# A change to a kernel

A Trainium2 kernel in raw Bass. Each change is traced through the code before it is run; then its result is given, and at the end why.

## The inputs

From the reference program:

~~~python
D_MODEL = 2048
BATCH = 1
SEQ = 256
DEPTH = 1
HEAD_DIM = 128
N_HEADS_DIFF = 6
N_HEADS_MOBA = 4
N_HEADS_DIL = 6
N_SELF_HEADS = N_HEADS_DIFF + N_HEADS_MOBA + N_HEADS_DIL
W_DIFF = N_HEADS_DIFF * HEAD_DIM
W_MOBA = N_HEADS_MOBA * HEAD_DIM
W_DIL = N_HEADS_DIL * HEAD_DIM
MIX_WIDTH = W_DIFF + W_MOBA + W_DIL
DIFF_QK_DIM = HEAD_DIM // 2
Q_BLOCK = 128
MOBA_BLOCK = 256
MOBA_TOPK = 3
MOBA_Q_CHUNK = 64
DIL_PAIRS = ((128, 1), (512, 4), (2048, 16))
DIL_BLOCK = 128
N_BUCKETS = 32
REL_MAX_DIST = 2048
N_MEM = 256
N_MEM_HEADS = 4
MEM_WIDTH = N_MEM_HEADS * HEAD_DIM
D_FF = 5632
CONV_WIDTH = 3
NORM_EPS = 1e-6
NEG_INF = -1e30
MIX_WIDTH_2 = D_MODEL
NSA_HEADS = 8
NSA_KV_HEADS = 2
HEAD_DIM_2 = MIX_WIDTH_2 // 2 // NSA_HEADS
NSA_WIDTH = NSA_HEADS * HEAD_DIM_2
GQA_GROUP = NSA_HEADS // NSA_KV_HEADS
KV_WIDTH = NSA_KV_HEADS * HEAD_DIM_2
ROPE_DIM = HEAD_DIM_2 // 4
ROPE_THETA = 500000.0
CMP_LEN = 32
CMP_STRIDE = 16
CMP_HIDDEN = 2 * HEAD_DIM_2
SEL_LEN = 64
def setup_inputs(seed=0):
    out = dict(first_inputs(seed))
    for name, value in second_inputs(seed + 1).items():
        if name != "x":
            out[name + "_2"] = value
    return out
def setup_inputs(seed=0):
    import zlib
    import numpy as np
    out = dict(_drawn_inputs(seed))
    spreads = {}
    factors = {'g_mix': 2.874,
     'diff_subln': 4.049,
     'g_cross': 8.0,
     'g_mem': 8.0,
     'g_ffn': 3.803,
     'conv_b': 8.0,
     'ff1_pre_g_2': 4.503,
     'ff1_post_g_2': 6.37,
     'mix_pre_g_2': 3.498,
     'mix_post_g_2': 13.6,
     'cmp_pos_k_2': 8.0,
     'nsa_gate_b_2': 50.085,
     'conv_b_2': 3.144,
     'rg_b_a_2': 54.164,
     'rg_b_i_2': 40.398,
     'attn_out_g_2': 27.918,
     'rec_out_g_2': 27.885,
     'ff2_pre_g_2': 22.925,
     'ff2_post_g_2': 37.391,
     'ple_pre_g_2': 34.612,
     'ple_post_g_2': 25.516,
     'cmp_pos_v_2': 6.571}
    for name, (base, spread) in spreads.items():
        noise = np.random.default_rng([zlib.crc32(name.encode()), seed]).standard_normal(out[name].shape)
        drawn = base * np.exp(spread * noise) if base else spread * noise
        out[name] = __import__('jax').numpy.asarray(drawn.astype(out[name].dtype))
    for name, factor in factors.items():
        out[name] = (out[name] * factor).astype(out[name].dtype)
    return out
~~~

## The kernel

This version passes the check below. Parts that the changes do not touch are left out, as marked.

~~~python
import math
from contextlib import ExitStack
import numpy as np
import concourse.bass as bass
from concourse import mybir
F32 = mybir.dt.float32
F32R = mybir.dt.float32r
I32 = mybir.dt.int32
ALU = mybir.AluOpType
ACT = mybir.ActivationFunctionType
AX_X = mybir.AxisListType.X
P = 128
# ... lines 13 to 16 left out
FC = FF // P
# ... lines 18 to 38 left out
PHASES = [("w_in", 5, 8), ("w_in_b", 7, 8), ("w_out", 4, 8), ("w_ckv", 2, 8), ("w_cq", 1, 8), ("w_co", 4, 2),
          ("up", 22, 8), ("down", 4, 22), ("ff1_up", 22, 8), ("ff1_down", 4, 22),
          ("in_c", 1, 8), ("nsa", 9, 0), ("wo_a", 4, 4), ("wo_r", 4, 4),
          ("ff2_up", 22, 8), ("ff2_down", 4, 22), ("ple_gate", 4, 8), ("ple_proj", 4, 1)]
PH = {}
_u = _c = 0
for _name, _cbs, _upc in PHASES:
    PH[_name] = dict(name=_name, u0=_u, c0=_c, cbs=_cbs, upc=_upc)
# ... lines 47 to 144 left out
def program(nc, a, out):
    with ExitStack() as ctx:
# ... lines 147 to 165 left out
        HR = sb("HR", "h", [P, FC, 2, T], F32R)
# ... lines 167 to 171 left out
        S = sb("S", "s", [P, 2688])
# ... lines 173 to 177 left out
        acc = ctx.enter_context(nc.psum_tensor("acc", [P, 8, 512], F32))
# ... lines 179 to 183 left out
        t1_full, acc_free = sem("t1_full"), sem("acc_free")
# ... lines 185 to 227 left out
        def bank_of(g):
            return 4 * ((g + 1) % 2) if g < PH["in_c"]["c0"] else 4 * (g % 2)
        def t1_count(g):
            return g + 1 - (0 if g < 5 else 11 if g < 76 else 28)
        def stat_bank(ph):
            return (bank_of(ph["c0"]) + 4) % 8 + 3
# ... lines 234 to 242 left out
        NORMS = ["mix", "mem", "cross", "ffn", "final", "ff1_pre", "ff1_post", "mix_pre",
                 "attn", "rec", "mix_post", "ff2_pre", "ff2_post", "ple_pre", "ple_post"]
# ... lines 245 to 249 left out
        SRC = {n: 4 * i for i, n in enumerate(["ffn", "final", "ff1_pre", "mix_pre", "ff2_pre",
# ... lines 251 to 270 left out
        maps_of = [[m for m, (pp, _) in enumerate(maps) if pp == p] for p in range(16)]
# ... lines 272 to 305 left out
        T1R = sb("T1R", "t1", [P, 4, T], F32R)
        T2R = sb("T2R", "t2", [P, 4, T], F32R)
        XCH = [(T1R if c < 4 else T2R)[:, c % 4, :] for c in range(8)]
        XCL = [HR[:, c // 2, c % 2, :] for c in XC_LO]
        XC = HFc[:, OF + 8:OF + 16, :]
        LA = HFc[:, ZX:ZX + 8, :]
        IX = HF[:, CBR + 1616:CBR + 3664].rearrange("p (c t) -> p c t", t=T)
        A_ = OPF[:, 0:2048].rearrange("p (c t) -> p c t", t=T)
        SPC = [8, 16, 24, 32, 48]
        NSUM = [16, 40]
        block = ctx.enter_context(nc.Block())
        @block.sync
        def _(sp):
            def load_x(g):
                sp.dma_start(X[:, 4 * g:4 * g + 4, :], a["x"].rearrange("(c p) t -> p c t", p=P)[:, 4 * g:4 * g + 4, :])\
                  .then_inc(x_in[g], 16)
            def load(u, more, src):
                if u >= SLOTS:
                    sp.wait_ge(lo_done, more + (u - SLOTS + 1))
                s = u % SLOTS
                w = src.shape[-1]
                sp.dma_start(raw[:, s, :].rearrange("p (k n) -> p k n", n=w), src).then_inc(raw_full[s], 16)
            def stream(name, col, weight, rows=256, width=NB):
                ph = PH[name]
                def block(c, i):
                    for u in range(ph["upc"]):
                        w, first = weight(c), col(c, i)
                        if name == "w_in" and c == 0 and u < 4:
                            load_x(u)
                        src = w[u * rows:(u + 1) * rows, bass.ds(first, width)]
                        load(ph["u0"] + c * ph["upc"] + u, i * (2 * ph["upc"]),
                             src.rearrange("(k p) n -> p k n", p=P))
                run_blocks(sp, ph, block, peel=1 if name == "w_in" else 0)
            def plain(w, first=0):
                return (lambda c, i: i * (2 * NB) + (c * NB + first)), (lambda c: w)
            def pairs(g, u, first_u=0):
                return ((lambda c, i: i * NB + ((c // 2) * NB + (first_u if c % 2 else 0))),
                        (lambda c: u if c % 2 else g))
            stream("w_in", *plain(a["w_in"]))
            for s in range(56):
                cb, r = LATE_COLS[s // 8], s % 8
                load(PH["w_in_b"]["u0"] + s, 0,
                     a["w_in"][256 * r:256 * r + 256, NB * cb:NB * cb + NB].rearrange("(k p) n -> p k n", p=P))
            for s, (c, r) in enumerate(OUT_UNITS):
                load(PH["w_out"]["u0"] + s, 0,
                     a["w_out"][256 * r:256 * r + 256, NB * c:NB * c + NB].rearrange("(k p) n -> p k n", p=P))
            stream("w_ckv", *plain(a["w_ckv"]))
            stream("w_cq", *plain(a["w_cq"]))
            stream("w_co", *plain(a["w_co"]))
            stream("up", *pairs(a["w_up"], a["w_up"], FF))
            stream("down", *plain(a["w_down"]))
            stream("ff1_up", *pairs(a["ff1_w_gate_2"], a["ff1_w_up_2"]))
            stream("ff1_down", *plain(a["ff1_w_down_2"]))
            stream("in_c", *plain(a["w_in_2"], 1024))
            for s, unit in enumerate(STAGE):
                if unit[0] == "w":
                    _, _, col, u = unit
                    src = a["w_in_2"][256 * u:256 * u + 256, col:col + NB].rearrange("(k p) n -> p k n", p=P)
                elif unit[0] == "c":
                    src = a[("cmp_k_w1_2", "cmp_v_w1_2")[unit[1]]][512 * unit[2]:512 * unit[2] + 512, :]\
                        .rearrange("(l p) n -> p l n", p=P)
                elif unit[0] == "g":
                    src = a["w_in_2"][1024 * unit[1]:1024 * unit[1] + 1024, 2560:2560 + P].rearrange("(k p) n -> p k n", p=P)
                else:
                    src = a[("rg_w_a_2", "rg_w_i_2")[unit[1]]].rearrange("h i j -> i h j")
                load(PH["nsa"]["u0"] + s, 0, src)
            for name, row in (("wo_a", 0), ("wo_r", 1024)):
                for n in range(16):
                    c, u = n // 4, n % 4
                    load(PH[name]["u0"] + n, 0,
                         a["w_out_2"][row + 256 * u:row + 256 * u + 256, NB * c:NB * c + NB]
                         .rearrange("(k p) n -> p k n", p=P))
            stream("ff2_up", *pairs(a["ff2_w_gate_2"], a["ff2_w_up_2"]))
            stream("ff2_down", *plain(a["ff2_w_down_2"]))
            stream("ple_gate", *plain(a["w_ple_gate_2"]))
            stream("ple_proj", *plain(a["w_ple_proj_2"]))
            for g in range(4):
                sp.wait_ge(out_done, g + 1)
                sp.dma_start(out.rearrange("(c p) t -> p c t", p=P)[:, 4 * g:4 * g + 4, :],
                             X[:, 4 * g:4 * g + 4, :]).then_inc(out_stored, 16)
            sp.wait_ge(out_stored, 16 * 4)
        @block.tensor
        def _(pe):
            def stat(name, src, bank=7):
                pe.wait_ge(colsum_ready, N[name] + 1)
                pe.wait_ge(ones_set, 1)
# ... lines 392 to 397 stand in the diff
                chunks = 1024 // width
                def block(c, i):
                    g = ph["c0"] + c
                    if g == 1:
                        pe.wait_ge(rt_sb, 1)
                    if g >= 2:
                        pe.wait_ge(acc_free, i * 2 + (g - 1))
                    b = bank_of(g)
                    for u in range(ph["upc"]):
                        n = ph["u0"] + c * ph["upc"] + u
                        s = n % SLOTS
                        ready(u)
                        pe.wait_ge(lo_done, i * (2 * ph["upc"]) + (n + 1))
                        for k in range(chunks):
                            x = opr(chunks * u + k)
                            last = u == ph["upc"] - 1 and k == chunks - 1
                            first = u == 0 and k == 0
                            for t in range(tiles):
                                col = k * width + t * P
                                if t % 2 == 0 or first:
                                    pe.matmul(acc[:, b + t, :], wh[:, s, col:col + P], x,
                                              start=first, stop=False)
                                mm = pe.matmul(acc[:, b + t, 0:T], wl[:, s, col:col + P], x[:, 0, :],
                                               start=False, stop=last and t % 2 == 0)
                                if t % 2 == 1 and not first:
                                    mm = pe.matmul(acc[:, b + t, :], wh[:, s, col:col + P], x,
                                                   start=False, stop=last)
                        mm.then_inc(units_used, 1)
                    if norm and isinstance(i, int) and c == 0:
                        stat(norm, colsum, bank=stat_bank(ph))
                    if after:
                        after(c)
                run_blocks(pe, ph, block, peel=2 if after else 1 if norm else 0)
            def from_op(first, per_unit=2):
                return (lambda k: OPR[:, k, :, :]), (lambda u: pe.wait_ge(xs_lo, first + per_unit * (u + 1)))
            pe.wait_ge(tab_loaded, 48)
            pe.matmul(acc[0:16, 2, :], HF[0:32, 0:16], HF[0:32, 512:1024], start=True, stop=True).then_inc(rt_ps, 1)
            gemm("w_in", *from_op(XS["mix"]), norm="mix")
            pe.wait_ge(cst_loaded, 16)
            def unit(n, g, ks, first, last):
                s = n % SLOTS
                pe.wait_ge(lo_done, n + 1)
                for k in range(2):
                    for t in range(4):
                        col = k * NB + t * P
                        dst, w_hi, w_lo = shared_tile(g, t), wh[:, s, col:col + P], wl[:, s, col:col + P]
                        pe.matmul(dst, w_hi, ks[k][:, 0, :], start=first and k == 0 and t % 2 == 0, stop=False,
                                  skip_group_check=True)
                        pe.matmul(dst, w_hi, ks[k][:, 1, :], start=False, stop=False, skip_group_check=True)
                        mm = pe.matmul(dst, w_lo, ks[k][:, 0, :], start=False, stop=last and k == 1,
                                       skip_group_check=True)
                mm.then_inc(units_used, 1)
            def scores(p):
                h = HEADS[p]
                pe.wait_ge(a_q, p + 1)
                if p == 6:
                    pe.wait_ge(d_var, 3)
                for m in maps_of[p]:
                    if m >= 2:
                        pe.wait_ge(a_sb, m if p >= 6 else m - 1)
                    lo, hi = (64 * maps[m][1], 64 * maps[m][1] + 64) if h < 6 else (0, P)
                    q, k, b = Qrev[p % 2], HFc[:, KC[h], :], score_bank(m)
                    pe.matmul(acc[:, b, 0:256], q[lo:hi, 0:P], k[lo:hi, :], start=True, stop=True)
                    pe.matmul(acc[:, b, 256:384], q[lo:hi, P:T], k[lo:hi, 0:P],
                              start=True, stop=True).then_inc(a_s, 1)
                if 1 <= p < 6:
                    pe.wait_ge(a_pt, p)
                if p >= 1:
                    pe.wait_ge(v_nat, p)
                for kt in range(2):
                    mm = pe.transpose(turned_v(p)[:, kt * P:(kt + 1) * P],
                                      HFc[:, VC[h], kt * P:(kt + 1) * P], ident[:, :])
                mm.then_inc(v_tp, 1)
            def turn(p):
                pe.wait_ge(a_pn, p + 1)
                if p >= 1:
                    pe.wait_ge(a_pt, p)
                if p < 6:
                    pe.wait_ge(v_nat, p + 1)
                pe.transpose(acc[:, 6, 0:P], Pn[:, 0:P], ident[:, :])
# ... lines 478 to 489 left out
                          start=False, stop=True).then_inc(a_o, 1)
            def attention(step):
                p = place_of(step, lambda p: LAG[p] + 1)
                if p is not None:
                    values(p)
                p = place_of(step, lambda p: LAG[p])
                if p is not None:
                    turn(p)
                p = place_of(step, lambda p: 0)
                if p is not None:
                    scores(p)
                if step in (28, 31, 34):
                    j = (step - 28) // 3
                    pe.wait_ge(d_sq, j + 1)
                    pe.matmul(acc[:, 4 + j, :], ones[:, :], HF[:, DSQ + 512 * j:DSQ + 512 * (j + 1)],
                              start=True, stop=True).then_inc(d_ps, 1)
            for s in range(56):
                g, u = PH["w_in_b"]["c0"] + s // 8, s % 8
                if u == 0:
                    pe.wait_ge(acc_free, g - 1)
                unit(PH["w_in_b"]["u0"] + s, g, [OPR[:, 2 * u + k, :, :] for k in range(2)], u == 0, u == 7)
                attention(s)
            for s, (c, r) in enumerate(OUT_UNITS):
                g = PH["w_out"]["c0"] + c
                first, last = s in (0, 6, 16, 24), s in (13, 15, 23, 31)
                if first:
                    pe.wait_ge(acc_free, g - 1)
                pe.wait_ge(xs_lo, XS["attn1"] + (13 if r in (3, 4) else 9 if r >= 5 else 3))
                unit(PH["w_out"]["u0"] + s, g, [HR[:, OUT_AT[2 * r + k], :, :] for k in range(2)], first, last)
                attention(56 + s)
                if s == 25:
                    stat("mem", colsum)
            gemm("w_ckv", lambda k: OPR[:, k, :, :], lambda u: pe.wait_ge(xs_lo, XS["mem"] + 16))
            gemm("w_cq", lambda k: HR[:, k, :, :], lambda u: pe.wait_ge(xs_lo, XS["cross"] + 2 * (u + 1)))
            pe.wait_ge(acc_free, PH["w_cq"]["c0"])
            stat("cross", colsum, bank=stat_bank(PH["w_cq"]))
            pe.wait_ge(proj_out, 8)
            for n in range(2):
                for j in range(4):
                    h, kt = (4 * n + j) // 2, j % 2
                    mm = pe.transpose(acc[:, 6 + n, j * P:(j + 1) * P],
                                      HFc[:, MKV + 4 + h, kt * P:(kt + 1) * P], ident[:, :])
                mm.then_inc(m_vtp, 1)
            mv = HF[:, MV:MV + 1024].rearrange("p (h t d) -> p h t d", h=4, t=2)
            Pm = [S[:, 0:512], S[:, 512:1024]]
            PTm = [S[:, 1024:1536], S[:, 1536:2048]]
            def m_scores(h):
                if h >= 2:
                    pe.wait_ge(m_p, h - 1)
                for t in range(2):
                    mm = pe.matmul(acc[:, h % 2, t * T:(t + 1) * T], HFc[:, MQ + h, t * P:(t + 1) * P],
                                   HFc[:, MKV + h, :], start=True, stop=True)
                mm.then_inc(m_s, 1)
            def m_turn(h):
                pe.wait_ge(m_pn, h + 1)
                if h >= 2:
                    pe.wait_ge(m_pt, h - 1)
                for kt in range(2):
                    for t in range(2):
                        mm = pe.transpose(acc[:, 2 + h % 2, kt * T + t * P:kt * T + (t + 1) * P],
                                          Pm[h % 2][:, t * T + kt * P:t * T + (kt + 1) * P], ident[:, :])
                mm.then_inc(m_tp, 1)
            def m_values(h):
                pe.wait_ge(m_pt, h + 1)
                if h >= 2:
                    pe.wait_ge(xs_lo, XS["catt"] + h - 1)
                for kt in range(2):
                    mm = pe.matmul(acc[:, 4 + h % 2, 0:T], mv[:, h, kt, :], PTm[h % 2][:, kt * T:(kt + 1) * T],
                                   start=(kt == 0), stop=(kt == 1))
                mm.then_inc(m_o, 1)
            pe.wait_ge(m_vnat, 2)
            m_scores(0)
            for h in range(4):
                if h + 1 < 4:
                    m_scores(h + 1)
                m_turn(h)
                m_values(h)
            pe.wait_ge(xs_lo, XS["catt"] + 4)
            gemm("w_co", *from_op(XS["catt"]))
            def from_hidden(f):
# ... lines 570 to 579 stand in the diff
            vcn = HF[0:NCMP, NC + 30:NC + 286].rearrange("p (g d) -> p g d", g=2)
            vsw = HF[:, NV:NV + 1024].rearrange("p (b g t d) -> p b g t d", b=2, g=2, t=2)
            swap = HF[0:32, OF * T:OF * T + 32]
            def gate_unit(n, g, u):
                s = n % SLOTS
                pe.wait_ge(lo_done, n + 1)
                for k in range(8):
                    x, first, last = OPR[:, 8 * u + k, :, :], u == 0 and k == 0, u == 1 and k == 7
                    w_hi, w_lo, dst = wh[:, s, k * P:(k + 1) * P], wl[:, s, k * P:(k + 1) * P], shared_tile(g, 0)
                    pe.matmul(dst, w_hi, x[:, 0, :], start=first, stop=False, skip_group_check=True)
                    pe.matmul(dst, w_hi, x[:, 1, :], start=False, stop=False, skip_group_check=True)
                    mm = pe.matmul(dst, w_lo, x[:, 0, :], start=False, stop=last, skip_group_check=True)
                mm.then_inc(units_used, 1)
            def cmp_unit(n, c, u):
                s = n % SLOTS
                if u == 0:
                    pe.wait_ge(cb_lo, 2 - c)
                pe.wait_ge(lo_done, n + 1)
                for k in range(4):
                    l = 4 * u + k
                    bh = CBRT[:, 2 * c, l * 30:l * 30 + P]
                    bl = CBRT[:, 2 * c + 1, l * 30:l * 30 + P]
                    w_h, w_l = wh[:, s, k * T:(k + 1) * T], wl[:, s, k * T:(k + 1) * T]
                    pe.matmul(acc[:, 4 + c, 0:T], bh, w_h, start=(l == 0), stop=False)
                    pe.matmul(acc[:, 4 + c, 0:T], bl, w_h, start=False, stop=False)
                    mm = pe.matmul(acc[:, 4 + c, 0:T], bh, w_l, start=False, stop=(l == 31))
                mm.then_inc(units_used, 1)
            def gate_pairs(n, r):
                s = n % SLOTS
                pe.wait_ge(xc_lo, 8)
                pe.wait_ge(lo_done, n + 1)
                for j in range(4):
                    q = 4 * r + j
                    if q == 0:
                        pe.wait_ge(acc_free, g0 + 8)
                        pe.wait_ge(rope_rd, 7)
                    if q >= 3:
                        pe.wait_ge(r_sig, q - 2)
                    for t in range(2):
                        h = 2 * j + t
                        dst = acc[:, RG_BANKS[q], t * T:(t + 1) * T]
                        w_hi, w_lo = wh[:, s, h * P:(h + 1) * P], wl[:, s, h * P:(h + 1) * P]
                        pe.matmul(dst, w_hi, XCH[h], start=(t == 0), stop=False, skip_group_check=True)
                        pe.matmul(dst, w_hi, XCL[h], start=False, stop=False, skip_group_check=True)
                        mm = pe.matmul(dst, w_lo, XCH[h], start=False, stop=True, skip_group_check=True)
                    if j < 3:
                        mm.then_inc(r_ps, 1)
                mm.then_inc(units_used, 1)
            def n_scores(h):
                g = h // 4
                if h == 0:
                    pe.wait_ge(c_kv, 1)
                    pe.wait_ge(v_nat, 18)
                pe.wait_ge(rope_done, 5 if h < 4 else 6 if h < 6 else 7)
                if h >= 1:
                    pe.wait_ge(n_pt, h)
                q = HFc[:, h, :]
                for br, kc in ((0, 12 + g), (1, 16 + g)):
                    pe.matmul(acc[:, 4 + br, 0:P], q[:, 0:P], HFc[:, kc, 0:P], start=True, stop=True)
                    pe.matmul(acc[:, 4 + br, P:3 * P], q[:, P:T], HFc[:, kc, :], start=True, stop=True)
                for t in range(2):
                    mm = pe.matmul(acc[:, 4, 384 + NCMP * t:384 + NCMP * (t + 1)], q[:, t * P:(t + 1) * P],
                                   kTc[:, NCMP * g:NCMP * (g + 1)], start=True, stop=True)
                mm.then_inc(n_s, 1)
            def n_turn(h):
                pn = nsa_p[h % 2]
                pe.wait_ge(n_pn, h + 1)
                for br in range(2):
                    o = 416 * br
                    pe.transpose(acc[:, 4 + br, 0:P], pn[:, o:o + P], ident[:, :])
                    pe.transpose(acc[:, 4 + br, P:2 * P], pn[:, o + P:o + 2 * P], ident[:, :])
                    pe.transpose(acc[:, 4 + br, 2 * P:3 * P], pn[:, o + 2 * P:o + 3 * P], ident[:, :])
                for t in range(2):
                    mm = pe.transpose(acc[0:NCMP, 4 + t, 3 * P:4 * P],
                                      pn[:, 384 + NCMP * t:384 + NCMP * (t + 1)], ident[:, :])
                mm.then_inc(n_tp, 1)
            ptt = HF[:, NPT:NPT + 768].rearrange("p (b n) -> p b n", b=2)
            ptc = HF[0:NCMP, NPT + 768:NPT + 1024]
            def n_values(h):
                g = h // 4
# ... lines 660 to 669 left out
            def rope(step):
                if step in TURNS_OF_ROPE:
# ... lines 672 to 675 left out
                    else:
                        pe.wait_ge(acc_free, g0 + (0, 1, 1, 2, 3, 4, 4)[j])
# ... lines 678 to 688 left out
            def turn_values(b):
                if b == 0:
                    pe.wait_ge(rope_rd, 4)
                else:
                    pe.wait_ge(v_nat, 17)
                    pe.wait_ge(acc_free, g0 + 3)
                for j in range(4):
                    g, kt = j // 2, j % 2
                    mm = pe.transpose(acc[:, 7, j * P:(j + 1) * P],
                                      HFc[:, 14 + 4 * b + g, kt * P:(kt + 1) * P], ident[:, :])
                mm.then_inc(v_tp, 1)
            def compressed(step):
                if step == 47:
                    pe.wait_ge(v_nat, 18)
                    pe.wait_ge(c_gelu, 2)
                    for c in range(2):
                        for j in range(2):
                            mm = pe.transpose(acc[:, 7, (2 * c + j) * 30:(2 * c + j + 1) * 30],
                                              CHID[c][:, j * P:(j + 1) * P], ident[0:30, 0:30])
                    mm.then_inc(c_tp, 1)
                if step == 48:
                    pe.wait_ge(c_tps, 1)
                    pe.wait_ge(w2_loaded, 32)
                    for j in range(2):
                        pe.matmul(acc[:, 7, 0:30], W2[0][:, j * P:(j + 1) * P], CHIDT[:, 0, j, :],
                                  start=(j == 0), stop=(j == 1))
                    for g in range(2):
                        for j in range(2):
                            mm = pe.matmul(acc[0:NCMP, 7, P + g * P:P + (g + 1) * P],
                                           CHIDT[:, 1, j, NCMP * g:NCMP * (g + 1)],
                                           W2[1][:, j * P:(j + 1) * P], start=(j == 0), stop=(j == 1))
                    mm.then_inc(c_out, 1)
            for s, item in enumerate(STAGE):
                n = n0 + s
                if item[0] == "w":
                    _, e, _, u = item
                    first, last = u == (4 if e == 8 else 0), u == (3 if e == 8 else 7)
                    if first:
                        pe.wait_ge(acc_free, g0 + e - 1)
                    unit(n, g0 + e, [OPR[:, 2 * u + k, :, :] for k in range(2)], first, last)
                elif item[0] == "c":
                    cmp_unit(n, item[1], item[2])
                elif item[0] == "g":
                    if item[1] == 0:
                        pe.wait_ge(acc_free, g0 + 3)
                    gate_unit(n, g0 + 4, item[1])
                else:
                    gate_pairs(n, item[1])
                rope(s)
                if s in (25, 38):
                    turn_values((25, 38).index(s))
                compressed(s)
                if s == 50:
                    pe.wait_ge(c_kv, 1)
                    pe.wait_ge(gt_sig, 1)
                    for t in range(2):
                        mm = pe.transpose(acc[:, 7, 24 * t:24 * t + 24], HFc[0:24, ZG, t * P:(t + 1) * P],
                                          ident[0:24, 0:24])
                    mm.then_inc(gt_tp, 1)
                if s - 4 in NSTART:
                    n_values(NSTART.index(s - 4))
                if s - 3 in NSTART:
                    n_turn(NSTART.index(s - 3))
                if s in NSTART:
                    n_scores(NSTART.index(s))
            for n in range(16):
                c, u = n // 4, n % 4
                if u == 0:
                    pe.wait_ge(acc_free, PH["wo_a"]["c0"] + c - 1)
                pe.wait_ge(xs_lo, XS["nsa"] + 2 * u + 2)
                unit(PH["wo_a"]["u0"] + n, PH["wo_a"]["c0"] + c, [OPR[:, 8 + 2 * u + k, :, :] for k in range(2)],
                     u == 0, u == 3)
                if n == 1:
                    stat("attn", colsum)
            for n in range(16):
                c, u = n // 4, n % 4
                if u == 0:
                    pe.wait_ge(acc_free, PH["wo_r"]["c0"] + c - 1)
                pe.wait_ge(xs_lo, XS["nsa"] + 8 + 2 * u + 2)
                unit(PH["wo_r"]["u0"] + n, PH["wo_r"]["c0"] + c, [OPR[:, 2 * u + k, :, :] for k in range(2)],
# ... lines 769 to 778 stand in the diff
        @block.scalar
        def _(act):
            act.dma_start(vec[:, :], a["vec"]).then_inc(vec_loaded, 16)
            act.dma_start(SM[0:24, 56:57], a["gate_b"]).then_inc(gb_loaded, 16)
            act.dma_start(ident[:, :], a["cst"][:, 0:P]).then_inc(cst_loaded, 16)
            act.dma_start(HF[0:32, 0:16], a["table"]).then_inc(tab_loaded, 16)
            act.dma_start(HF[0:32, 512:1024], a["onehot"]).then_inc(tab_loaded, 16)
            act.dma_start(HF[0:16, 1024:1536], a["diag"]).then_inc(tab_loaded, 16)
            act.dma_start(T2[:, 0, :], a["lam"].rearrange("a n -> (a n)").partition_broadcast(P))\
               .then_inc(lam_loaded, 16)
            def split(u, i, upc=0):
                s = u % SLOTS
                act.wait_ge(raw_full[s], i * (2 * upc * 16 // SLOTS) + 16 * (u // SLOTS + 1))
                if u >= SLOTS:
                    act.wait_ge(units_used, i * (2 * upc) + (u - SLOTS + 1))
                act.activation(wh[:, s, :], raw[:, s, :], ACT.Copy).then_inc(hi_done, 1)
            def splits(ph, c, i, first=0, end=None):
                for u in range(first, end or ph["upc"]):
                    n = ph["u0"] + c * ph["upc"] + u + LEAD
                    if n < UNITS:
                        split(n, i, ph["upc"])
            def take(ph, c, i, tiles=4, used=None):
                g = ph["c0"] + c
                if used is None:
                    act.wait_ge(units_used, i * (2 * ph["upc"]) + (ph["u0"] + (c + 1) * ph["upc"]))
                else:
                    act.wait_ge(units_used, used)
                if g >= 1:
                    act.wait_ge(acc_free, i * 2 + g)
                b = bank_of(g)
                act.activation(T1[:, 0:tiles, :], acc[:, b:b + tiles, T:2 * T], ACT.Copy).then_inc(t1_full, 1)
            def gemm(name, after=lambda c, i: None, tiles=4, norm=None):
                ph = PH[name]
                def block(c, i):
                    if norm and isinstance(i, int) and c == 0:
                        std(norm)
                    else:
                        splits(ph, c, i)
                    take(ph, c, i, tiles)
                    after(c, i)
                run_blocks(act, ph, block, peel=1 if norm else 0)
            def std(name, dst=RSTD, factor=1.0):
                act.wait_ge(inv_ready, N[name] + 1)
                act.activation(dst[:, :], S[:, 2304:2304 + T], ACT.Sqrt, scale=factor * factor)\
                   .then_inc(rstd_ready, 1)
            def prep(src, gain, dst, norm=None, ph=None, sq=None):
                for c in range(DC):
                    if ph and c >= 6 and c % 2 == 0:
                        split(ph["u0"] + LEAD + c // 2 - 3, 0)
                    if norm == "cross" and c % 4 == 0:
                        act.wait_ge(acc_free, PH["w_out"]["c0"] + c // 4 + 1)
                    elif norm and c % 4 == 0:
                        act.wait_ge(ssq_src, SRC[norm] + c // 4 + 1)
                    act.activation(dst(c), src(c), ACT.Copy, scale=v(gain, c)).then_inc(xs_hi, 1)
                if ph:
                    for u in range(DC // 2 - 3, ph["upc"]):
                        split(ph["u0"] + LEAD + u, 0)
                        if sq:
                            square(sq, u - (DC // 2 - 3))
                    if sq:
                        square(sq, 3)
            def square(name, g):
                if g == 3:
                    act.wait_ge(sq_added, 3 * PRE[name] + 2)
                act.activation(SQ_AT[g], X[:, 4 * g:4 * g + 4, :].rearrange("p c t -> p (c t)"), ACT.Square)\
                   .then_inc(sq_done, 1)
            act.wait_ge(vec_loaded, 16)
            for u in range(DC // 2):
                if u % 2 == 0:
                    act.wait_ge(x_in[u // 2], 16)
                for c in (2 * u, 2 * u + 1):
                    act.activation(OPR[:, c, 0, :], X[:, c, :], ACT.Copy, scale=v("g_mix", c)).then_inc(xs_hi, 1)
                split(u, 0)
            act.wait_ge(rt_sb, 1)
            act.dma_start(rtab_dram.ap(), HF[0:16, 1536:2048]).then_inc(rt_out, 16)
            for u in range(DC // 2, DC // 2 + LEAD):
                split(u, 0)
                square("mix", u - DC // 2)
            act.wait_ge(lam_sum, 1)
            act.activation(SM[:, LAMS + 2:LAMS + 4], SM[:, LAMS:LAMS + 2], ACT.Exp).then_inc(lam_exp, 1)
# ... lines 859 to 866 left out
            def q_rev(p):
# ... lines 868 to 870 left out
                elif p == 6:
                    act.wait_ge(acc_free, PH["w_in_b"]["c0"] + 5)
                elif p == 12:
                    act.wait_ge(acc_free, PH["w_in_b"]["c0"] + 7)
# ... lines 875 to 893 left out
            def o_hi(p):
# ... lines 895 to 899 left out
                else:
                    act.activation(HR[:, OUT_AT[h], 0, :], src, ACT.Copy).then_inc(xs_hi, 1)
            def attention(step):
# ... lines 903 to 917 left out
                for j in range(3):
# ... lines 919 to 922 left out
                    if step == 32 + 3 * j:
                        act.wait_ge(d_mix, j + 1)
                        act.activation(HR[:, 2 * j:2 * j + 2, 0, :], sq.rearrange("p (c t) -> p c t", t=T), ACT.Copy)\
# ... lines 926 to 944 left out
            prep(lambda c: X[:, c, :], "g_cross", lambda c: HR[:, c, 0, :], "cross", PH["w_ckv"], "cross")
# ... lines 946 to 971 left out
            def ff_up(name, f, conv, norm):
                ph = PH[name]
                def pair(j, i):
# ... lines 975 to 997 left out
                    act.activation(HR[:, bass.ds(i * 4 + 4 * j, 4), 0, :], T2[:, :, :], ACT.Copy).then_inc(hid_hi, 1)
# ... lines 999 to 1003 left out
            std("final")
            prep(lambda c: X[:, c, :], "ff1_pre_g_2", lambda c: OPR[:, c, 0, :], "ff1_pre", PH["ff1_up"], "ff1_pre")
            ff_up("ff1_up", 1, False, "ff1_pre")
            gemm("ff1_down")
            std("ff1_post", factor=0.5)
            prep(lambda c: X[:, c, :], "mix_pre_g_2", lambda c: OPR[:, c, 0, :], "mix_pre", PH["in_c"], "mix_pre")
# ... lines 1010 to 1012 left out
            gemm("in_c", norm="mix_pre")
            n0, g0 = PH["nsa"]["u0"], PH["nsa"]["c0"]
# ... lines 1015 to 1051 left out
            for s in range(84):
# ... lines 1053 to 1075 left out
                if s == 49:
                    act.wait_ge(gb_loaded, 16)
                    act.wait_ge(acc_free, g0 + 5)
# ... lines 1079 to 1086 left out
                if s in CONV0:
                    act.wait_ge(acc_free, g0 + (6 if s < 60 else 7))
# ... lines 1089 to 1134 left out
            std("mix_post")
            prep(lambda c: X[:, c, :], "ff2_pre_g_2", lambda c: OPR[:, c, 0, :], "ff2_pre", PH["ff2_up"], "ff2_pre")
            ff_up("ff2_up", 2, False, "ff2_pre")
            gemm("ff2_down")
            std("ff2_post", factor=0.5)
            prep(lambda c: X[:, c, :], "ple_pre_g_2", lambda c: OPR[:, c, 0, :], "ple_pre", PH["ple_gate"], "ple_pre")
# ... lines 1141 to 1143 left out
            act.activation(HR[:, 8:10, 0, :], HF[:, 12288:12800].rearrange("p (c t) -> p c t", t=T),
# ... lines 1145 to 1149 left out
            gemm("ple_gate", gate_after, norm="ple_pre")
# ... lines 1151 to 1153 left out
        def _(dve):
# ... lines 1155 to 1167 left out
            def collect(ph, c, i, dst, tiles=4):
                g = ph["c0"] + c
                dve.wait_ge(t1_full, i * 2 + t1_count(g))
                b = bank_of(g)
                dve.tensor_tensor(dst, acc[:, b:b + tiles, 0:T], T1[:, 0:tiles, :], ALU.add).then_inc(acc_free, 1)
            def collected(ph, c, i):
                dve.wait_ge(acc_free, i * 2 + (ph["c0"] + c + 1))
            def gemm(name, evac, norm=None):
                ph = PH[name]
                def block(c, i):
                    if norm and isinstance(i, int) and c == 0:
                        fold(norm)
                        rstd(norm, bank=stat_bank(ph))
# ... lines 1181 to 1216 left out
            def rstd(name, width=D, bank=7, wait=True):
# ... lines 1218 to 1220 left out
                dve.tensor_scalar(var, acc[:, bank, 0:T], 1.0 / width, EPS, ALU.mult, ALU.add).then_inc(var_ready, 1)
# ... lines 1222 to 1326 left out
            def o_lo(p):
                if p >= 6:
                    at = OUT_AT[HEADS[p]]
                    dve.wait_ge(xs_hi, XS["attn1"] + 3 + p - 5)
                    dve.tensor_tensor(HR[:, at, 1, :], acc[:, 7, 0:T][:, ::-1],
                                      HR[:, at, 0, :].bitcast(F32), ALU.subtract).then_inc(xs_lo, 1)
            def sub_norm(step):
                for j in range(3):
# ... lines 1335 to 1347 left out
                    if step == 33 + 3 * j:
                        dve.wait_ge(xs_hi, XS["attn1"] + j + 1)
                        dve.tensor_tensor(HR[:, 2 * j:2 * j + 2, 1, :], sq.rearrange("p (c t) -> p c t", t=T),
                                          HR[:, 2 * j:2 * j + 2, 0, :].bitcast(F32), ALU.subtract).then_inc(xs_lo, 1)
            def evac_in(e):
                g, cb = PH["w_in_b"]["c0"] + e, LATE_COLS[e]
                dve.wait_ge(units_used, PH["w_in_b"]["u0"] + 8 * e + 8)
                dve.tensor_tensor(HFc[:, 4 * cb:4 * cb + 4, :], shared_tiles(g), bc(RSTD[:, :], 4), ALU.mult)\
                   .then_inc(acc_free, 1)
            def evac_out(c, s):
                dve.wait_ge(units_used, PH["w_out"]["u0"] + s + 1)
                x = X[:, 4 * c:4 * c + 4, :]
                dve.tensor_tensor(x, shared_tiles(PH["w_out"]["c0"] + c), x, ALU.add).then_inc(acc_free, 1)
# ... lines 1361 to 1390 left out
            prep(XS["cross"], lambda c: X[:, c, :], "g_cross", HR, PH["w_ckv"], sq="cross")
# ... lines 1392 to 1397 left out
            rstd("cross", bank=stat_bank(PH["w_cq"]))
# ... lines 1399 to 1426 left out
            def ff_up(name, f, conv, norm):
                ph = PH[name]
                def pair(j, i):
                    n = 11 * f + j + 1
                    if j == 0:
                        fold(norm)
                        rstd(norm, bank=stat_bank(ph))
# ... lines 1434 to 1459 left out
                    dve.tensor_tensor(HR[:, bass.ds(i * 4 + 4 * j, 4), 1, :], T2[:, :, :],
                                      HR[:, bass.ds(i * 4 + 4 * j, 4), 0, :].bitcast(F32), ALU.subtract)\
# ... lines 1462 to 1469 left out
            gemm("down", residual("final"))
            dve.wait_ge(ssq_src, SRC["final"] + 4)
            fold("final", X[:, 12:16, :])
            rstd("final")
# ... lines 1474 to 1481 left out
            prep_x(XS["ff1"], "ff1_pre_g_2", PH["ff1_up"], "ff1_pre", final_scale)
            ff_up("ff1_up", 1, False, "ff1_pre")
            gemm("ff1_down", to_y(Y, 0))
            dve.wait_ge(acc_free, PH["in_c"]["c0"])
            fold("ff1_post", Y[:, 12:16, :])
            rstd("ff1_post")
            prep_x(XS["mixp"], "mix_pre_g_2", PH["in_c"], "mix_pre",
                   post_norm(Y, 0, "ff1_post_g_2", ssq_src, SRC["mix_pre"]))
            gemm("in_c", scaled(8, RSTD, 8), norm="mix_pre")
            n0, g0 = PH["nsa"]["u0"], PH["nsa"]["c0"]
# ... lines 1492 to 1530 left out
            def rotate(j, chunk, bank):
# ... lines 1532 to 1536 left out
                dve.tensor_tensor(part, acc[0:32, bank, :].rearrange("p (c t) -> p c t", t=T),
# ... lines 1538 to 1599 left out
            def evac_stage(e, step):
# ... lines 1601 to 1603 left out
                dve.tensor_tensor(HFc[:, c:c + n, :], src, bc(RSTD[:, :], n), ALU.mult).then_inc(acc_free, 1)
# ... lines 1605 to 1691 left out
            for n in range(16):
                if n % 4 == 3:
# ... lines 1694 to 1696 left out
                    dve.tensor_tensor(HFc[:, 4 * c:4 * c + 4, :], shared_tiles(ph["c0"] + c), bc(RSTD[:, :], 4),
                                      ALU.mult).then_inc(acc_free, 1)
# ... lines 1699 to 1715 left out
            for n in range(16):
                if n % 4 == 3:
# ... lines 1718 to 1720 left out
                    dve.tensor_tensor(T2[:, :, :], shared_tiles(ph["c0"] + c), bc(RSTDM[:, :], 4), ALU.mult)\
                       .then_inc(acc_free, 1)
                    dve.wait_ge(acc_free, ph["c0"] + c + 1)
# ... lines 1724 to 1731 left out
            dve.wait_ge(acc_free, PH["ff2_up"]["c0"])
            fold("mix_post", HFc[:, 12:16, :])
            rstd("mix_post")
            prep_x(XS["ff2"], "ff2_pre_g_2", PH["ff2_up"], "ff2_pre",
                   post_norm(HFc, 0, "mix_post_g_2", ssq_src, SRC["ff2_pre"]))
            ff_up("ff2_up", 2, False, "ff2_pre")
            gemm("ff2_down", to_y(Y, 0))
            dve.wait_ge(acc_free, PH["ple_gate"]["c0"])
            fold("ff2_post", Y[:, 12:16, :])
            rstd("ff2_post")
            prep_x(XS["ple"], "ple_pre_g_2", PH["ple_gate"], "ple_pre",
                   post_norm(Y, 0, "ff2_post_g_2", ssq_src, SRC["ple_pre"]))
            dve.wait_ge(xs_hi, XS["p"] + 1)
            dve.tensor_tensor(HR[:, 8:10, 1, :], HF[:, 12288:12800].rearrange("p (c t) -> p c t", t=T),
                              HR[:, 8:10, 0, :].bitcast(F32), ALU.subtract).then_inc(xs_lo, 1)
            gemm("ple_gate", scaled(0, RSTD, 0, done=pg_pre), norm="ple_pre")
# ... lines 1748 to 1762 left out
        def _(gp):
# ... lines 1764 to 1786 left out
            squares("final", four(X, n=3), ssq_src, SRC["final"] + 1)
            squares("ff1_post", four(Y, n=3), acc_free, PH["ff1_down"]["c0"] + 1)
            squares("attn", four(HFc, OF, 1), n_of, 8, 0)
            squares("rec", four(HFc, OF + 8, 1), r_h, 1, 0)
            squares("mix_post", four(HFc, n=3), wo_done, 1)
            squares("ff2_post", four(Y, n=3), acc_free, PH["ff2_down"]["c0"] + 1)
# ... lines 1793 to 1797 left out
def kernel(**inputs):
# ... lines 1799 to 1811 left out
    arrays["vec"] = _np.ascontiguousarray(_np.concatenate(
        [_np.asarray(inputs[name]).reshape(-1, P) for name, _ in VECS], axis=0).T)
# ... lines 1814 to 1820 left out
~~~

## The check

Each version is built for the chip and then run in the instruction-level simulator with its race detector on. The run must end, and the outputs must be finite and agree with the reference within bounds. A version can fail by a data race, a semaphore race, a deadlock, NaN or inf, wrong values, a read of memory that it has not written, or a refusal by the build. The simulator fills memory that was never written with NaN and refuses most reads of bytes that still belong to an earlier tile.

## Change 1, to the kernel above

~~~diff
--- before.py
+++ after.py
@@ -392,6 +392,14 @@
                 pe.matmul(acc[:, bank, 0:T], ones[:, :], src, start=True, stop=True).then_inc(stat_ready, 1)
                 pe.wait_ge(var_ready, N[name] + 1)
             colsum = S[:, 1024:1280]
+            def keep_busy(n, x, bank):
+                for _ in range(n):
+                    pe.matmul(acc[:, bank, :], x[:, 0, 0:P], x, start=True, stop=True)
+            def seam(name, x, following):
+                pe.wait_ge(acc_free, PH[following]["c0"] - 1)
+                keep_busy(20, x, 4 - bank_of(PH[following]["c0"] - 1))
+                stat(name, colsum)
+                keep_busy(28, x, 4 - bank_of(PH[following]["c0"] - 1))
             def gemm(name, opr, ready, tiles=4, norm=None, after=None):
                 ph = PH[name]
                 width = 1024 // (8 if tiles == 1 else 2)
@@ -570,10 +578,10 @@
                 return (lambda k: HR[:, k, :, :]), (lambda u: pe.wait_ge(hid_lo, 11 * f + u // 2 + 1))
             gemm("up", *from_op(XS["ffn"]), norm="ffn")
             gemm("down", *from_hidden(0))
-            stat("final", colsum)
+            seam("final", HR[:, 0, :, :], "ff1_up")
             gemm("ff1_up", *from_op(XS["ff1"]), norm="ff1_pre")
             gemm("ff1_down", *from_hidden(1))
-            stat("ff1_post", colsum)
+            seam("ff1_post", HR[:, 0, :, :], "in_c")
             gemm("in_c", *from_op(XS["mixp"]), norm="mix_pre")
             n0, g0 = PH["nsa"]["u0"], PH["nsa"]["c0"]
             kTc = HF[:, NC:NC + 30]
@@ -769,10 +777,10 @@
                      u == 0, u == 3)
                 if n == 1:
                     stat("rec", colsum)
-            stat("mix_post", colsum)
+            seam("mix_post", T1R[:, 0:2, :], "ff2_up")
             gemm("ff2_up", *from_op(XS["ff2"]), norm="ff2_pre")
             gemm("ff2_down", *from_hidden(2))
-            stat("ff2_post", colsum)
+            seam("ff2_post", HR[:, 0, :, :], "ple_gate")
             gemm("ple_gate", *from_op(XS["ple"]), norm="ple_pre")
             gemm("ple_proj", lambda k: HR[:, 8 + k, :, :], lambda u: pe.wait_ge(xs_lo, XS["p"] + 1))
             stat("ple_post", colsum)
~~~

### Trace

1. The hunks, in order.
   - Hunk 1 adds `keep_busy(n, x, bank)`, which issues n matmuls with stationary `x[:, 0, 0:P]` and moving `x` into `acc[:, bank, :]`. It also adds `seam(name, x, following)`: a wait on `acc_free`, 20 matmuls, the old `stat(name, colsum)` and 28 matmuls.
   - Hunk 2 turns the stats "final" and "ff1_post" into seams over `HR[:, 0, :, :]`.
   - Hunk 3 makes "mix_post" a seam over `T1R[:, 0:2, :]` and "ff2_post" one over `HR[:, 0, :, :]`.
   - No semaphore is added and no increment is added; one wait on `acc_free` is added per seam.

2. Block numbers from `PHASES`: w_in 0–4, w_in_b 5–11, w_out 12–15, w_ckv 16–17, w_cq 18, w_co 19–22, up 23–44, down 45–48, ff1_up 49–70, ff1_down 71–74, in_c 75, nsa 76–84, wo_a 85–88, wo_r 89–92, ff2_up 93–114, ff2_down 115–118, ple_gate 119–122. The four waits are therefore `acc_free` >= 48, 74, 92 and 118.

3. Can those waits block forever? `collect` raises `acc_free` once per block, and `collected` waits for `c0 + c + 1`, so value g+1 means block g is evacuated. The values 48, 74, 92 and 118 are reached by the evacuation of blocks 47, 73, 91 and 117. PE has already issued all of those matmuls before the seam, and no evacuation of these blocks waits on the seam's stat, which belongs to the next norm. The wait is also what `pe.wait_ge(acc_free, i * 2 + (g - 1))` asks for at the next phase's first block. No cycle appears.

4. Is the bank free? `bank_of(48)` = 4*(49%2) = 4, so "final" writes bank 0. Block 47 has 4*(48%2) = 0, banks 0–3, and has been collected. `bank_of(74)` = 4*(75%2) = 4, giving bank 0; block 73 held banks 0–3 and is collected at 74. `bank_of(92)` = 4*(92%2) = 0, giving bank 4. `bank_of(118)` = 4*(118%2) = 0, giving bank 4; block 117 had 4 and is collected at 118. The index is always 0 or 4, in range.

5. Does ScalarE still read the bank then? `take` copies the upper half to `T1` and raises `t1_full`. `collect` waits for `t1_full` before its own read and raises `acc_free` on completion. So `acc_free` covers both readers for blocks 47, 73 and 117.

6. Does the last block's evacuation collide? Blocks 48 and 74 are read out of banks 4–7 while PE writes bank 0; block 118 is read out of 0–3 while PE writes bank 4. The Trainium skill's PSUM page makes a collision a matter of one bank and quadrant, so different banks are safe. The stat in bank 7 waits for `colsum_ready`, and the fold behind it reads the last group, after block 48 or 74 was collected. That order is unchanged.

7. The in_c seam has a change of parity: `bank_of(75)` = 4*(75%2) = 4, the same base as block 74. Busy matmuls use bank 0 only. in_c then uses banks 4–7, with its stat in (4+4)%8+3 = 3. nsa block 76 reuses bank 0 later on the same PE queue with a new `start`. Nothing reads the busy results, and no group is open there.

8. The wo_r blocks use `shared_tile`, whose body is left out, so its banks cannot be derived. If it follows `bank_of`, block 91 is in bank 4 and is free at 92. If it stays within banks 0–3 beside the nsa work in 4–7, bank 4 was last used by the nsa scores and the transposes of `n_turn`. wo_a and wo_r wait on `xs_lo` for the mixed outputs, which come after those banks were consumed. No printed line puts a reader on bank 4 during the seam.

9. Operands: `x` is [P, 2, T] F32R, so the stationary is [128, 128] and the moving is 2 x 256 = 512 columns, the maximum. The output is 512 fp32, one bank. `gemm` already issues a moving `x` of that shape into `acc[:, b + t, :]`. Both operands are F32R in SBUF and start at partition 0. This is legal.

10. Who writes `HR[:, 0, :, :]`? `ff_up` writes both halves at index 0 in its first pair, and `from_hidden` made PE wait on `hid_lo` before the down GEMM. The next hidden write is behind a take that waits on `units_used`, incremented by a unit issued after the busy matmuls. The page on TensorE states that matmuls complete in program order, so that count covers the busy reads. in_c output goes to other chunks after its units. At the ple seam the early write is `HR[:, 8:10, ...]`, with source `HF[:, 12288:12800]`; index 0 covers columns 0–511. Lines 1010–1012 are left out.

11. Why not HR at mix_post? DVE writes `HFc[:, 0:16, :]` there, and HF appears to share bytes with HR under tag "h". T1R avoids this. T1R was filled as `XCH` in nsa, so its bytes are written. wo_r's printed evacuation uses `T2` and HFc, with no `take`.

12. Can `T1` be overwritten during the 28 later matmuls? The next `take` (block 93) waits for ff2_up units, behind them on PE. ScalarE's `square` goes to `SQ_AT`, whose location is unseen and might be T1. The start-up squares `u - DC // 2` for LEAD values give four groups, so LEAD is 4. `2*upc*16//SLOTS` must be exact for loops of 16 and 44 units, which suggests SLOTS = 4. Then the split of `u0 + LEAD + 5`, ahead of the first square, waits for `units_used` >= u0 + 6. That comes after the busy matmuls, so even a T1 square is ordered.

13. `post_norm` runs on DVE alongside the last 28 matmuls, and its body is left out. If it used T1 as scratch there would be a race. The printed call passes `HFc` as its source and shows no T1. No finding rests on these unseen lines.

14. Does the stat still work? `stat` ends with its wait on `var_ready`, so DVE has read bank 7 before the second burst. RSTD and colsum are untouched. Busy values are finite products and are overwritten by `start=True` on each bank's next use.

15. Weighing: the added matmuls write a freed bank with no reader, from operands already written, and the new waits repeat ones the next phase makes. The riskiest access is `T1R[:, 0:2, :]` in the 28 matmuls after the mix_post stat. On the `take` side it is closed by `act.wait_ge(units_used, ...)`; only the unseen scratch of `post_norm` stays open. A pass is forecast, with a data race there as the main alternative.

Verdict before the run: it passes the check (chance of passing: 79 in 100).

### Result

The version passed the check. It also gave the right result on a Trainium2 chip.

## Why change 1 passed

A near version failed with a data race:

~~~text
PsumBankConflict: PSUM bank conflict (core 0): Activation READ(acc) and the earlier PE WRITE(acc) both use PSUM bank 4, partitions 0-31, and nothing orders them: the earlier instruction is PE instruction #7711 and engine Activation is only synchronized with PE instructions through #7692.
Prior Instruction I-7673 :  PE Matmult out=[dt.float32@acc_set+2048:[[4096, 128], [1, 512]]] in=[dt.float32r@HR_55_set:[[22528, 128], [1, 512]], dt.float32r@HR_55_set:[[22528, 128], [1, 128]]] start_tensor_calc=True stop_tensor_calc=True tile_size=(128, 128) tile_position=(0, 0) 
[cut]
~~~

From that version to this one:

~~~diff
--- before.py
+++ after.py
@@ -393,11 +393,12 @@
                 pe.wait_ge(var_ready, N[name] + 1)
             colsum = S[:, 1024:1280]
-            def keep_busy(n, x):
+            def keep_busy(n, x, bank):
                 for _ in range(n):
-                    pe.matmul(acc[:, 4, :], x[:, 0, 0:P], x, start=True, stop=True)
-            def seam(name, x):
-                keep_busy(20, x)
+                    pe.matmul(acc[:, bank, :], x[:, 0, 0:P], x, start=True, stop=True)
+            def seam(name, x, following):
+                pe.wait_ge(acc_free, PH[following]["c0"] - 1)
+                keep_busy(20, x, 4 - bank_of(PH[following]["c0"] - 1))
                 stat(name, colsum)
-                keep_busy(28, x)
+                keep_busy(28, x, 4 - bank_of(PH[following]["c0"] - 1))
             def gemm(name, opr, ready, tiles=4, norm=None, after=None):
                 ph = PH[name]
@@ -578,8 +579,8 @@
             gemm("up", *from_op(XS["ffn"]), norm="ffn")
             gemm("down", *from_hidden(0))
-            seam("final", HR[:, 0, :, :])
+            seam("final", HR[:, 0, :, :], "ff1_up")
             gemm("ff1_up", *from_op(XS["ff1"]), norm="ff1_pre")
             gemm("ff1_down", *from_hidden(1))
-            seam("ff1_post", HR[:, 0, :, :])
+            seam("ff1_post", HR[:, 0, :, :], "in_c")
             gemm("in_c", *from_op(XS["mixp"]), norm="mix_pre")
             n0, g0 = PH["nsa"]["u0"], PH["nsa"]["c0"]
@@ -777,8 +778,8 @@
                 if n == 1:
                     stat("rec", colsum)
-            seam("mix_post", T1R[:, 0:2, :])
+            seam("mix_post", T1R[:, 0:2, :], "ff2_up")
             gemm("ff2_up", *from_op(XS["ff2"]), norm="ff2_pre")
             gemm("ff2_down", *from_hidden(2))
-            seam("ff2_post", HR[:, 0, :, :])
+            seam("ff2_post", HR[:, 0, :, :], "ple_gate")
             gemm("ple_gate", *from_op(XS["ple"]), norm="ple_pre")
             gemm("ple_proj", lambda k: HR[:, 8 + k, :, :], lambda u: pe.wait_ge(xs_lo, XS["p"] + 1))
~~~

The easiest place to break is the bank that the busy matmuls write. When PE reaches `seam("final", ...)`, block 48 may still be in evacuation: `bank_of(48)` is 4, and ScalarE's `take` reads `acc[:, b:b + tiles, T:2 * T]` in banks 4 to 7. That `take` waits on PE only through the block's own `units_used` (its other wait, on `acc_free`, is for the evacuation of the block before), so it is ordered after block 48's units and not after later matmuls.

The near version wrote `acc[:, 4, :]` without a wait. Its message shows that pair: an Activation read of `acc` in bank 4, an earlier PE write with moving and stationary from `HR`, and synchronization only through #7692, short of #7711. The message does not name the seam; it is likely "final", the first, and "ff1_post" has the same parity, since `bank_of(74)` is also 4.

Here `4 - bank_of(PH[following]["c0"] - 1)` gives bank 0 for both. `pe.wait_ge(acc_free, PH[following]["c0"] - 1)` waits for 48 or 74, so block 47 or 73 has left banks 0 to 3. `collect` raises `acc_free` after waiting on `t1_full`, so one count covers both readers. The Trainium skill's PSUM page gives the deciding rule: two engines may not use one bank and quadrant at once. The chip run of this version was right; no chip run of the near version is shown.

The trace in hindsight. The forecast was right. Steps 4 to 6 decided it: blocks 48 and 74 sit at base 4, the busy bank is 0, and `acc_free` covers ScalarE's read through `t1_full`. Recounted, the waits are 48, 74, 92 and 118 and the busy banks 0, 0, 4 and 4.



Step 8 rested on the left-out `shared_tile`, step 12 on guessed values of LEAD and SLOTS, and step 13 on the left-out `post_norm`. Steps 10 and 11 also depend partly on left-out writers. The pass shows no reported race on those accesses, and no wrong value; it does not confirm the guessed values or the unseen bodies.

To carry over. When filler matmuls are added between GEMM phases with alternating PSUM banks, compute the last block's base for each phase. Write the other half, and first wait for the count that shows both evacuating engines have finished with that half's previous block.
